# A change to a kernel

A Trainium2 kernel in Tile. Each change is traced through the code before it is run; then its result is given, and at the end why.

## The inputs

From the reference program:

~~~python
D_MODEL = 1024
BATCH = 1
SEQ = 256
DEPTH = 2
GRID_W = 64
ROPE_THETA = 10000.0
Q_BLOCK = 128
EPS = 1e-6
GQA_HEADS = 8
GQA_KV_HEADS = 2
GQA_GROUP = GQA_HEADS // GQA_KV_HEADS
GQA_HEAD_DIM = D_MODEL // 16
GQA_Q_W = GQA_HEADS * GQA_HEAD_DIM
GQA_KV_W = GQA_KV_HEADS * GQA_HEAD_DIM
MLA_HEADS = 8
MLA_NOPE_DIM = D_MODEL // 16
MLA_ROPE_DIM = D_MODEL // 32
MLA_V_DIM = D_MODEL // 16
MLA_QK_DIM = MLA_NOPE_DIM + MLA_ROPE_DIM
MLA_Q_RANK = (3 * D_MODEL) // 8
MLA_KV_RANK = D_MODEL // 4
MLA_OUT_W = MLA_HEADS * MLA_V_DIM
D_FF = 4 * D_MODEL
SPLIT_SIZES = (GQA_Q_W, GQA_KV_W, GQA_KV_W, MLA_Q_RANK, MLA_KV_RANK, MLA_ROPE_DIM, 2 * D_MODEL)
IN_W = sum(SPLIT_SIZES)
SPLIT_POINTS = [int(v) for v in np.cumsum(SPLIT_SIZES)[:-1]]
CHUNK = 64
RET_HEADS = 4
RET_DK = 64
RET_DV = 64
RET_THETA = 10000.0
DIFF_HEADS = 4
DIFF_DK = 64
DIFF_DV = 2 * DIFF_DK
ROPE_THETA_2 = 500000.0
ROPE_DIMS = DIFF_DK // 4
GLA_HEADS = 4
GLA_DK = 32
GLA_DV = 64
GLA_RANK = 16
N_GROUPS = 8
def setup_inputs(seed=0):
    out = dict(first_inputs(seed))
    for name, value in second_inputs(seed + 1).items():
        if name != "x":
            out[name + "_2"] = value
    return out
def setup_inputs(seed=0):
    import zlib
    import numpy as np
    out = dict(_drawn_inputs(seed))
    spreads = {}
    factors = {'b_mod_2': 2.992,
     'norm1_g_2': 8.0,
     'norm2_g_2': 5.113,
     'ret_norm_g_2': 8.0,
     'diff_q_g_2': 8.0,
     'diff_k_g_2': 8.0,
     'lam_q1_2': 8.0,
     'lam_k1_2': 8.0,
     'lam_q2_2': 8.0,
     'lam_k2_2': 8.0,
     'diff_sub_g_2': 8.0,
     'gla_w_a2_2': 3.653,
     'gla_b_a_2': 8.0,
     'gla_norm_g_2': 8.0,
     'router_b_2': 3.259}
    for name, (base, spread) in spreads.items():
        noise = np.random.default_rng([zlib.crc32(name.encode()), seed]).standard_normal(out[name].shape)
        drawn = base * np.exp(spread * noise) if base else spread * noise
        out[name] = jnp.asarray(drawn.astype(out[name].dtype))
    for name, factor in factors.items():
        out[name] = (out[name] * factor).astype(out[name].dtype)
    return out
~~~

## The kernel

This version passes the check below. Parts that the changes do not touch are left out, as marked.

~~~python
import math
from contextlib import ExitStack
import numpy as np
import concourse.bass as bass
import concourse.tile as tile
from concourse import mybir
from concourse._compat import with_exitstack
F = mybir.dt.float32
R = mybir.dt.float32r
BF = mybir.dt.bfloat16
I32 = mybir.dt.int32
U8 = mybir.dt.uint8
AF = mybir.ActivationFunctionType
OP = mybir.AluOpType
AX = mybir.AxisListType
PSUM = bass.MemoryType.PSUM
S, D, DEPTH, DFF = 256, 1024, 2, 4096
EPS = 1e-6
NE, NG, CAP = 32, 8, 64
NBLK = 8
# ... lines 21 to 33 left out
    def add(self, name, a):
        a = _f32(a).reshape(128, -1)
        self.cols[name] = (self.n, self.n + a.shape[1])
        self.parts.append(a)
        self.n += a.shape[1]
def _rope_axial(dim):
    half = dim // 2
    rows = S // 64
    row = np.repeat(np.arange(rows, dtype=np.float32), 64)
    col = np.tile(np.arange(64, dtype=np.float32), rows)
    inv = np.power(np.float32(10000.0), -np.arange(0, half, 2, dtype=np.float32) / np.float32(half)).astype(np.float32)
# ... lines 45 to 47 left out
    q = half // 2
    sg = np.ones(dim, np.float32)
    sg[:q] = -1
    sg[half:half + q] = -1
    tt = lambda a: a.reshape(2, 128, dim).transpose(1, 0, 2)
    return tt(c), tt(s * sg)
def constants():
# ... lines 55 to 57 left out
    b.add("ones", np.ones((128, 128)))
    b.add("tri", i[:, None] < i[None, :])
    ca, sa = _rope_axial(64)
    cb, sb = _rope_axial(32)
# ... lines 62 to 64 left out
    b.add("sinB", sb)
# ... lines 66 to 80 left out
        same = (i[:, None] // blk) == (i[None, :] // blk)
# ... lines 82 to 92 left out
    b.add("iota1", np.ones((128, 1)) * np.arange(1, 129)[None, :])
    b.add("gdesc", np.ones((128, 1)) * (8 - np.arange(8))[None, :])
    b.add("tri4", np.ones((128, 1)) * (np.arange(4)[None, :] < np.arange(4)[:, None]).reshape(1, 16))
    b.add("eidx", np.ones((128, 1)) * np.arange(32)[None, :])
    b.add("invf", np.ones((128, 1)) * _f32(INV_RET + INV_DIFF)[None, :])
# ... lines 98 to 114 left out
NROW = _n
@with_exitstack
def build(ctx, tc, I, out, cols, cols2, dbg=None):
# ... lines 118 to 120 left out
    cst = ctx.enter_context(tc.tile_pool(name="cst", bufs=1))
    big = ctx.enter_context(tc.tile_pool(name="big", bufs=1))
    wk = ctx.enter_context(tc.tile_pool(name="wk", bufs=1))
    ps = ctx.enter_context(tc.tile_pool(name="ps", bufs=1, space=PSUM))
    ctx.enter_context(tc.manual_schedule())
    def bank():
        return ps.tile([128, 512], F, name="bank", tag="bank", bufs=8)
    def mm(o, a, b, start, stop=False):
        pe.matmul(o, a, b, start=start, stop=stop, skip_group_check=True)
    def warm(n):
        p = bank()
        for _ in range(n):
            mm(p[:, :128], ident, ident, True, True)
    def small(w, dt=F, name="sm"):
        return wk.tile([128, w], dt, name=name, tag="sm%d" % w, bufs=6)
    def t2(shape=(128, 512), dt=F, name="t2"):
        return wk.tile(list(shape), dt, name=name, tag="t2", bufs=NT2)
# ... lines 138 to 141 left out
    st = {"issued": 0, "live": 0, "work": 0, "reserve": 0, "mod": 0, "due": 0, "ffn": False}
    gst = {"next": 0, "use": 0}
    tiles, when = {}, {}
    def add(name, src, k, n, split=None):
        jobs[name] = len(stream)
        stream.append((name, src, k, n, split))
    both = []
# ... lines 149 to 154 stand in the diff
                if len(both) == 2:
                    for ks, c in [(slice(a, a + TK), slice(0, n)) for a in range(0, k, TK)] if k == 8 else [
                            (slice(0, k), slice(0, 512)), *[(slice(a, a + KQ), slice(512, n)) for a in range(0, k, KQ)]]:
                        for a, b in both:
                            nc.sync.dma_start(a[:, ks, c], b[:, ks, c])
# ... lines 160 to 171 left out
    def slot(name, shape, dt=F):
        st["work"] += 1
        assert st["live"] + st["work"] <= NSLOT, (name, st)
        return big.tile(shape, dt, name=name, tag="slot", bufs=NSLOT)
    def free(n=1):
        st["work"] -= n
        pump()
    def reserve(n):
        st["reserve"] = n
        pump()
# ... lines 182 to 191 left out
    def plan():
        late = []
        for name, _, k, n, split in stream:
# ... lines 195 to 199 left out
            elif split and split != "turns":
                for kk, c0, c1 in split:
                    grans.append((name, kk, c0, c1))
    def ahead(limit):
        while gst["next"] < min(limit, len(grans)):
            name, kk, c0, c1 = grans[gst["next"]]
# ... lines 206 to 209 left out
            hi = wk.tile([128, 512], R, name="wh", tag="wh", bufs=NSPLIT)
            lo = wk.tile([128, 512], R, name="wl", tag="wl", bufs=NSPLIT)
            act.activation(hi[:, :n], src, AF.Copy)
            gt[gst["next"]] = (hi, lo)
            low.append((lo[:, :n], src, hi[:, :n].bitcast(F), gst["next"]))
            gst["next"] += 1
# ... lines 216 to 218 left out
    def low_part():
        if low:
            a, b, c, _ = low.pop(0)
            dve.tensor_tensor(a, b, c, op=OP.subtract)
    def gran(name, kk, c0):
        i = gst["use"]
        assert grans[i][:3] == (name, kk, c0), (grans[i], name, kk, c0)
        ahead(i + NSPLIT)
# ... lines 227 to 233 left out
        if st["mod"]:
            st["due"] += st["mod"]
            if st["due"] >= 1:
                st["due"] -= 1
                next(mod_gen)
# ... lines 239 to 243 left out
    def tok_part(name, kk, c0, c1, ah, al, k, outs, start, stop):
        wh, wl = gran(name, kk, c0)
        n = c1 - c0
        for t in range(2):
            mm3(outs[t], ah[:, k, t * 128:(t + 1) * 128], al[:, k, t * 128:(t + 1) * 128],
                wh[:, :n], wl[:, :n], start, stop)
    def chan_part(name, kk, c0, c1, bh, bl, k, banks, start, stop):
        wh, wl = gran(name, kk, c0)
        for c in range((c1 - c0) // 128):
            o = banks[c // 2][:, (c % 2) * 256:(c % 2) * 256 + 256]
            s = start and c % 2 == 0
            sl = slice(c * 128, (c + 1) * 128)
            mm(o, wh[:, sl], bh[:, k], s)
            mm(o, wh[:, sl], bl[:, k], False)
            mm(o, wl[:, sl], bh[:, k], False, stop)
    x = cst.tile([128, 2, D], F, name="x")
    for t in range(2):
        nc.sync.dma_start(x[:, t], I["x"][t * 128:(t + 1) * 128, :])
    C = cst.tile([128, I["cst"].shape[1]], F, name="C")
    act.dma_start(C[:, :128], I["cst"][:, :128])
    def K(name, *shape):
        a, b = cols[name]
        v = C[:, a:b]
        if len(shape) == 2:
            v = v.rearrange("p (a b) -> p a b", b=shape[1])
        return v
    sumI = K("sumI")
    ident, ones, tri = K("ident"), K("ones"), K("tri")
# ... lines 272 to 274 left out
    rows = cst.tile([128, DEPTH, NROW], F, name="rows")
    cact = cst.tile([128, 8], F, name="cact")
    def load_vec(l):
        raw = t2((128, 128), name="raw")
        pool.memset(raw, 0.0)
        for nm, w in VEC:
            o = VOFF[nm]
            if w == 1:
                for h in range(2):
                    nc.sync.dma_start(raw[o:o + 1, h * 64:h * 64 + 64], I[nm][l:l + 1, :])
                continue
            nc.sync.dma_start(raw[o:o + w, :], I[nm][l:l + 1, :].rearrange("o (r c) -> (o r) c", c=128))
# ... lines 287 to 291 left out
    def load_rows():
        for nm, w in ROWS:
            o = ROFF[nm][0]
            src = I[nm]
# ... lines 296 to 341 left out
    def rstd(ss, n, late=False):
# ... lines 343 to 350 left out
        dve.tensor_scalar(i, v.bitcast(I32), 1, None, op0=OP.logical_shift_right)
        dve.tensor_scalar(r.bitcast(I32), i, -1.0, 1597463007.0, op0=OP.mult, op1=OP.add)
        for _ in range(3):
# ... lines 354 to 361 left out
    def to_pair(hi, lo, src, scale=None):
# ... lines 363 to 369 left out
        for _ in norm_steps(*a, **kw):
            pass
    def norm_steps(src, dg, n, hi, lo, A, B=None):
# ... lines 373 to 397 left out
    def x_stats(steps=False):
        ss = small(4)
        def quarter(h, t):
            sumsq(ss[:, h * 2 + t:h * 2 + t + 1], x[:, t, h * 512:(h + 1) * 512], True)
        def total():
            s2 = small(2)
# ... lines 404 to 443 left out
    class Post:
# ... lines 445 to 447 left out
        def half(self, h):
            for t in range(2):
                sumsq(self.ss[:, h * 2 + t:h * 2 + t + 1], self.acc[t][h], True)
            for t in range(2):
                self.ag[h, t] = t2(name="ag")
                dve.tensor_tensor(self.ag[h, t], self.acc[t][h], self.gain[:, h * 512:(h + 1) * 512], op=OP.mult)
        def add(self, sq=None):
            s2 = small(2)
            pool.tensor_tensor(s2, self.ss[:, 0:2], self.ss[:, 2:4], op=OP.add)
            if sq is not None:
                pool.tensor_tensor(s2, s2, sq[1], op=OP.mult)
            r = rstd(s2, D)
            if sq is not None:
                pool.tensor_tensor(r, r, sq[0], op=OP.mult)
            for h in range(2):
                for t in range(2):
                    sl = slice(h * 512, (h + 1) * 512)
                    dve.scalar_tensor_tensor(x[:, t, sl], self.ag[h, t], r[:, t:t + 1], x[:, t, sl], op0=OP.mult, op1=OP.add)
    def next_norm(steps, n=2):
        for _ in range(n):
# ... lines 468 to 502 left out
    def rows_of(ap):
        return ap.rearrange("(p k) n -> p k n", p=128)
    def kp(ap):
# ... lines 506 to 523 left out
    def stream_first(l):
# ... lines 525 to 534 left out
        half = [(k, c, c + 512) for c in (0, 512) for k in range(4)]
# ... lines 536 to 554 left out
        nm, su = small(2), small(2)
        dve.tensor_reduce(nm, S3, axis=AX.X, op=OP.max, negate=True)
# ... lines 557 to 566 left out
    def attention(n, qk, heads_of, pair, vsrc, fill):
        Sb, PD, PT, full_, PS, cnt = {}, {}, {}, [], {}, {}
# ... lines 569 to 608 left out
    def first_layer(l):
# ... lines 610 to 618 left out
        before = next_norm(norm_steps(x_chunk, None, 8, uh, ul, V(l, "pre_mix_g") if l else put_col(st["first"])), 2 if l else 1)
# ... lines 620 to 667 left out
        def rope_a():
            act.activation(T[:, 0].rearrange("p (t c) -> p t c", t=2), Z[:, :, 0:640], AF.Square)
            ss = small(20)
# ... lines 671 to 729 left out
        w3 = lambda a, z: a.rearrange("p t (w e) -> p t w e", w=2)[:, :, :, z:z + 8]
# ... lines 731 to 742 left out
        G = slot("G", [128, 16, 256])
# ... lines 744 to 767 left out
        for _ in gate(0):
            pass
        last = gate(1)
        for _ in range(6):
            next(last)
        for _ in ra_:
# ... lines 774 to 788 left out
        for _ in last:
# ... lines 790 to 875 left out
        for _ in range(2):
# ... lines 877 to 880 left out
        for h in range(2):
            for t in range(2):
                acc[t][h] = bank()
            for k in range(8):
# ... lines 885 to 890 left out
                if h and k == 1:
                    post.half(0)
            done("wo%d_%d" % (l, h))
        free(1)
        post.half(1)
# ... lines 896 to 899 left out
        U = slot("U2", [128, 2, 8, 256], R)
        uh, ul = U[:, 0], U[:, 1]
        before = next_norm(norm_steps(x_chunk, None, 8, uh, ul, V(l, "pre_ffn_g")))
        H = slot("H", [128, 2, 2, 4, 256], R)
        def up(j):
            nm = "up%d_%d" % (l, j)
            o = [bank() for _ in range(2)]
# ... lines 907 to 911 left out
            def evac(b):
                hh = t2(name="hh")
                hi, lo = (H[:, j % 2, q, b * 2:b * 2 + 2] for q in range(2))
                return [lambda: act.activation(hh, o[b], AF.Relu), lambda: act.activation(hh, hh, AF.Square),
                        lambda: act.activation(hi, hh, AF.Copy),
                        lambda: dve.tensor_tensor(lo, hh, hi.bitcast(F), op=OP.subtract)]
# ... lines 918 to 920 left out
        rsq = (small(2), small(2))
# ... lines 922 to 929 left out
        acc = [[bank() for _ in range(2)] for _ in range(2)]
        post = Post(acc, gain)
        for j in range(8):
            if j == 6 and l:
                reserve(5)
# ... lines 935 to 938 left out
            for k, h in ([(k, h) for h in range(2) for k in range(4)] if j == 7 else [(k, h) for k in range(4) for h in range(2)]):
                tok_part("dn%d_%d" % (l, j), k, h * 512, h * 512 + 512, H[:, j % 2, 0], H[:, j % 2, 1], k,
                         [acc[0][h], acc[1][h]], j == 0 and k == 0, j == 7 and k == 3)
                if j == 7 and h and k == 0:
                    post.half(0)
            done("dn%d_%d" % (l, j))
        free(2)
        post.half(1)
# ... lines 947 to 949 left out
    C2W = I["cst2"].shape[1]
    router = cst.tile([128, 8, NE], F, name="router")
    rbias = cst.tile([128, NE], F, name="rbias")
    wa2 = cst.tile([16, 2, 128], F, name="wa2")
    pos_i = cst.tile([128, 2], I32, name="pos_i")
    def load_second():
        nc.sync.dma_start(router, kp(I["router_w_2"]))
        nc.sync.dma_start(g2run, I["norm2_g_2"].rearrange("l (p k) -> p l k", p=128))
        nc.sync.dma_start(rbias, I["router_b_2"][None, :].to_broadcast([128, NE]))
        nc.sync.dma_start(wa2, I["gla_w_a2_2"].rearrange("l r c -> r l c"))
        nc.sync.dma_start(pos_i, I["positions_2"].rearrange("o (t p) -> p (o t)", p=128))
# ... lines 961 to 966 left out
    def tables():
# ... lines 968 to 973 left out
        posf = small(2)
# ... lines 975 to 978 left out
        for t in range(2):
            dve.tensor_scalar(ang[:, t * NF:(t + 1) * NF], K("invf"), posf[:, t:t + 1], None, op0=OP.mult)
        yield
        dve.tensor_scalar(k, ang, 1.0 / tp, MAGIC, op0=OP.mult, op1=OP.add)
        dve.tensor_scalar(k, k, MAGIC, None, op0=OP.subtract)
        dve.tensor_scalar(kh, k, 1.0 / 2048.0, MAGIC, op0=OP.mult, op1=OP.add)
        dve.tensor_scalar(kh, kh, MAGIC, 2048.0, op0=OP.subtract, op1=OP.mult)
        dve.tensor_tensor(kl, k, kh, op=OP.subtract)
        yield
        src = ang
        for kk, p_ in ((kh, p1), (kl, p1), (kh, p2), (kl, p2), (k, p3)):
            dve.scalar_tensor_tensor(r, kk, -p_, src, op0=OP.mult, op1=OP.add)
            src = r
            yield
        dve.tensor_scalar(kh, r, math.pi / 2, None, op0=OP.add)
        dve.tensor_scalar(kl, kh, math.pi, -tp, op0=OP.is_gt, op1=OP.mult)
        dve.tensor_tensor(kh, kh, kl, op=OP.add)
        dve.tensor_scalar(kh, kh, lim, -lim, op0=OP.min, op1=OP.max)
        yield
        for cmp_, edge in ((OP.is_gt, math.pi), (OP.is_lt, -math.pi)):
            dve.tensor_scalar(kl, r, edge, -math.copysign(tp, edge), op0=cmp_, op1=OP.mult)
            dve.tensor_tensor(r, r, kl, op=OP.add)
            yield
# ... lines 1002 to 1005 left out
        for ct, sn, a, w in ((cosR, sinR, 0, 32), (cosD, sinD, 32, 8)):
            for h in range(2):
                dve.tensor_copy(ct[:, :, h * w:(h + 1) * w], k3[:, :, a:a + w])
                dve.tensor_scalar(sn[:, :, h * w:(h + 1) * w], u3[:, :, a:a + w], 1.0 if h else -1.0, None, op0=OP.mult)
                yield
        for l in range(DEPTH):
            li = 0.8 - 0.6 * math.exp(-0.3 * l)
            pr, sm, ex = t2((128, 2, 64), name="pr"), small(2), small(2)
            for i, (a, b) in enumerate((("lam_q1_2", "lam_k1_2"), ("lam_q2_2", "lam_k2_2"))):
                dve.tensor_tensor(pr[:, i], RW(l, a), RW(l, b), op=OP.mult)
            dve.tensor_reduce(sm, pr, axis=AX.X, op=OP.add)
            act.activation(ex, sm, AF.Exp)
            dve.tensor_tensor(neglam[l], ex[:, 1:2], ex[:, 0:1], op=OP.subtract)
            dve.tensor_scalar(neglam[l], neglam[l], -li, None, op0=OP.add)
            yield
# ... lines 1021 to 1023 left out
    def stream_second(l):
        w = kp(I["w_in_2"][l])
        add("H%d" % l, w[:, :, 3072:3344], 8, 272, full(8, 272))
        add("G%d" % l, w[:, :, 2560:3072], 8, 512, full(8, 512))
        for nm, a in (("D1", 1024), ("D2", 1536), ("D3", 2048), ("R1", 0), ("R2", 512)):
            add("%s_%d" % (nm, l), w[:, :, a:a + 512], 8, 512, full(8, 512))
        for h in range(2):
            add("out%d_%d" % (l, h), kp(I["w_out_2"][l])[:, :, h * 512:(h + 1) * 512], 8, 512, "out")
# ... lines 1032 to 1038 stand in the diff
            sq, ss = t2((128, g * e), name="sq"), small(g)
            act.activation(sq, src, AF.Square)
            dve.tensor_reduce(ss, sq.rearrange("p (g e) -> p g e", e=e), axis=AX.X, op=OP.add)
            if over is None:
                hold["r"] = rstd(ss, e)
                return
            ee, r = small(g), small(g)
            pool.tensor_tensor(ee, over, over, op=OP.mult)
            pool.tensor_scalar(ee, ee, EPS, None, op0=OP.mult)
            pool.tensor_scalar(r, ss, 1.0 / e, None, op0=OP.mult)
# ... lines 1049 to 1066 left out
    def second_mix(l):
        reserve(6)
        ms = lambda i: modc[l][:, i * 8:i * 8 + 8]
        c2 = slot("c2", [128, C2W + 224 + 1536 + 128])
        act.dma_start(c2[:, :C2W], I["cst2"])
# ... lines 1072 to 1076 left out
        GB = slot("GB", [128, 4096])
# ... lines 1078 to 1082 left out
        act.dma_start(GB[:, 2560:2560 + 896], I["m8"])
        DA = slot("DA", [128, 4096])
# ... lines 1085 to 1087 left out
        a1 = small(8)
        dve.scalar_tensor_tensor(a1, ms(1), 1.0, V(l, "norm1_g_2"), op0=OP.add, op1=OP.mult)
        HT = slot("HT", [128, 2, 8, 256], R)
        hh, hl = HT[:, 0], HT[:, 1]
        before = next_norm(norm_steps(x_hat(DA[:, :2048].rearrange("p (t e) -> p t e", t=2)), None, 8, hh, hl, a1, ms(0)))
        oa, ob = bank(), bank()
        for k in range(8):
            before(k)
            wh, wl = gran("H%d" % l, k, 0)
            mm(oa[:, :256], wh[:, 0:128], hh[:, k], k == 0)
            mm(oa[:, :256], wh[:, 0:128], hl[:, k], False)
            mm(oa[:, :256], wl[:, 0:128], hh[:, k], False, k == 7)
            for t in range(2):
                q = slice(t * 128, (t + 1) * 128)
                mm3(ob[:, t * 256:(t + 1) * 256], hh[:, k, q], hl[:, k, q], wh[:, 16:272], wl[:, 16:272], k == 0 and t == 0, k == 7)
# ... lines 1103 to 1108 left out
        gcol = [small(1), small(1)]
        for s_, nm in enumerate(("diff_q_g_2", "diff_k_g_2")):
# ... lines 1111 to 1114 left out
            pool.tensor_scalar(gcol[s_], V(l, nm), 1.0, K2("norot"), op0=OP.subtract, op1=OP.mult)
# ... lines 1116 to 1118 left out
        for k in range(8):
            wh, wl = gran("G%d" % l, k, 0)
            for c in range(2):
                o = oa[:, c * 256:(c + 1) * 256]
                sl = slice(c * 128, (c + 1) * 128)
                mm(o, wh[:, sl], hh[:, k], k == 0 and c == 0)
                mm(o, wh[:, sl], hl[:, k], False)
                mm(o, wl[:, sl], hh[:, k], False, k == 7)
            for t in range(2):
                q = slice(t * 128, (t + 1) * 128)
                mm3(ob[:, t * 256:(t + 1) * 256], hh[:, k, q], hl[:, k, q], wh[:, 256:512], wl[:, 256:512], k == 0 and t == 0, k == 7)
# ... lines 1130 to 1148 left out
        MX = slot("MX", [128, 4096])
# ... lines 1150 to 1153 left out
        for t in range(2):
            tk = slice(t * 128, (t + 1) * 128)
# ... lines 1156 to 1160 left out
        sgate = wk.tile([128, 2, 512], F, name="sgate", tag="brow", bufs=1)
        def proj(nm, evac):
            o = [bank() for _ in range(2)]
            for k in range(8):
                tok_part(nm, k, 0, 512, hh, hl, k, o, k == 0, k == 7)
                yield
            done(nm)
            later(*evac(o))
        def qk_evac(s):
            def f(o):
                ss, hold_ = small(16), {}
                v4 = QK[:, s].rearrange("p t (g e) -> p t g e", e=64)
                def squares(t):
                    sq = t2(name="sq")
                    act.activation(sq, o[t], AF.Square)
                    dve.tensor_reduce(ss[:, t * 8:(t + 1) * 8], sq.rearrange("p (g e) -> p g e", e=64), axis=AX.X, op=OP.add)
# ... lines 1177 to 1188 left out
        for _ in proj("D1_%d" % l, qk_evac(0)):
# ... lines 1190 to 1316 left out
        def ret_t(t):
# ... lines 1318 to 1321 left out
            tk = slice(t * 128, (t + 1) * 128)
# ... lines 1323 to 1344 left out
        def d_soft(v, n, first_sum):
            nm, su = small(2), small(1)
            dve.tensor_reduce(nm, v, axis=AX.X, op=OP.max, negate=True)
            P = t2((128, 2, 256), name="P")
            for j, s_ in enumerate((first_sum, su)):
                act.activation(P[:, j, :n], v[:, j], AF.Exp, bias=nm[:, j:j + 1], accum_out=s_)
            return P, first_sum, su, n
        def d_join(P, su0, su1, n):
            r = small(1)
# ... lines 1354 to 1361 left out
        sums = [small(4) for _ in range(2)]
        turned = None
        for i in range(nu + 4):
# ... lines 1365 to 1385 left out
            if a is not None:
                if h % 2 == 0:
                    oD.append(bank())
                for tt in range(2):
                    od = oD[0][:, tt * 256 + h % 2 * 128:tt * 256 + h % 2 * 128 + 128]
                    hs = slice(h * 128, (h + 1) * 128)
# ... lines 1392 to 1407 left out
        for _ in rr_:
            pass
        free(1)
# ... lines 1411 to 1416 left out
        for a in range(2):
            w0, w1 = Ws[a]
            for j in range(2):
                h = 2 * a + j
                e = slice(h * 64, (h + 1) * 64)
# ... lines 1422 to 1432 left out
        free(2)
        to_mt(4)
        g1 = bcast_row(ms(2))
        a2, an = small(8, name="a2"), small(8, name="an")
        ra = t2((128, 8, NE), name="ra")
        dve.scalar_tensor_tensor(a2, modr[:, l, 1], 1.0, g2run[:, l], op0=OP.add, op1=OP.mult)
        dve.scalar_tensor_tensor(an, ms(4), 1.0, V(l, "norm2_g_2"), op0=OP.add, op1=OP.mult)
        pool.tensor_tensor(ra, router, an[:, :, None].to_broadcast([128, 8, NE]), op=OP.mult)
# ... lines 1441 to 1445 left out
        for h in range(2):
            out_part(h, OUT_ORDER[3])
            done("out%d_%d" % (l, h))
            sl = slice(h * 512, (h + 1) * 512)
            for t in range(2):
                tmp = t2(name="pn")
                dve.tensor_tensor(tmp, out_o[h][t], g1[:, sl], op=OP.mult)
                (dve if h else pool).tensor_tensor(x[:, t, sl], x[:, t, sl], tmp, op=OP.add)
# ... lines 1454 to 1490 stand in the diff
        xT = [t2((128, 2, 256), name="xT") for _ in range(4)]
        steps = x_stats(True)
        def turn(k0, on_act):
            p = bank()
# ... lines 1495 to 1512 left out
        for k in range(8):
            mm(p[:, :NE], ms(3)[:, k:k + 1].to_broadcast([128, 128]), router[:, k], k == 0, k == 7)
        rb = small(32, name="rb")
# ... lines 1516 to 1524 left out
        dve.tensor_copy(rb, p[:, :NE])
        def quarter(tag, dt=F):
            return wk.tile([128, 512], dt, name="q" + tag, tag=tag, bufs=NSPLIT)
        p = lo_
        warm(WARM)
        B64 = lambda nm: wk.tile([128, 64], F, name=nm, tag="rt64", bufs=8)
        sc, bi = B64("sc"), B64("bi")
        th = B64("th")
# ... lines 1533 to 1535 left out
        xr = [[wk.tile([128, 4, 128], F, name="xr", tag=("macc", "wh")[h], bufs=(NACC, NSPLIT)[h]) for h in range(2)] for t in range(2)]
# ... lines 1537 to 1539 left out
        dve.scalar_tensor_tensor(bi.rearrange("p (t e) -> p t e", t=2), th.rearrange("p (t e) -> p t e", t=2), 0.5,
                                 rbias[:, None, :].to_broadcast([128, 2, NE]), op0=OP.mult, op1=OP.add)
        pool.tensor_scalar(sc, th, 0.5, 0.5, op0=OP.mult, op1=OP.add)
        b4 = bi.rearrange("p (g u w) -> p g u w", u=2, w=2)
        mx, s2 = small(32, name="mx").rearrange("p (g u) -> p g u", u=2), small(32, name="s2").rearrange("p (g u) -> p g u", u=2)
        dve.tensor_tensor(mx, b4[:, :, :, 0], b4[:, :, :, 1], op=OP.max)
        dve.tensor_tensor(s2, b4[:, :, :, 0], b4[:, :, :, 1], op=OP.add)
        gs, g2, gs_m = small(16), small(16), small(2)
        dve.tensor_tensor(gs, mx[:, :, 0], mx[:, :, 1], op=OP.add)
        dve.tensor_tensor(g2, s2[:, :, 0], s2[:, :, 1], op=OP.max)
        dve.tensor_tensor(gs, gs, g2, op=OP.max)
        v3 = lambda a: a.rearrange("p (t g) -> p t g", t=2)
        dve.tensor_reduce(gs_m, v3(gs), axis=AX.X, op=OP.max)
        dve.tensor_tensor(v3(gs), v3(gs), gs_m[:, :, None].to_broadcast([128, 2, NG]), op=OP.is_equal)
        dve.tensor_tensor(v3(gs), v3(gs), K("gdesc")[:, None, :].to_broadcast([128, 2, NG]), op=OP.mult)
        dve.tensor_reduce(gs_m, v3(gs), axis=AX.X, op=OP.max)
        dve.tensor_tensor(v3(gs), v3(gs), gs_m[:, :, None].to_broadcast([128, 2, NG]), op=OP.is_equal)
        gsel = gs
        tb, v4 = B64("tb"), small(8)
        dve.tensor_tensor(tb.rearrange("p (g e) -> p g e", e=4), bi.rearrange("p (g e) -> p g e", e=4),
                          gsel[:, :, None].to_broadcast([128, 16, 4]), op=OP.mult)
        dve.tensor_reduce(v4, tb.rearrange("p (t g e) -> p t e g", t=2, e=4), axis=AX.X, op=OP.add)
# ... lines 1562 to 1564 left out
        gtm, eqm, rank = small(32, name="mx"), small(32, name="s2"), small(8)
        q4 = lambda a: a.rearrange("p (t i j) -> p t i j", t=2, i=4)
        dve.tensor_tensor(q4(gtm), vj, vi, op=OP.is_gt)
        dve.tensor_tensor(q4(eqm), vj, vi, op=OP.is_equal)
        dve.tensor_tensor(eqm.rearrange("p (t c) -> p t c", t=2), eqm.rearrange("p (t c) -> p t c", t=2),
                          K("tri4")[:, None, :].to_broadcast([128, 2, 16]), op=OP.mult)
        dve.tensor_tensor(gtm, gtm, eqm, op=OP.add)
        dve.tensor_reduce(rank, gtm.rearrange("p (i j) -> p i j", j=4), axis=AX.X, op=OP.add)
        dve.tensor_scalar(rank, rank, 1.5, None, op0=OP.is_lt)
        sel, wgt, den, rd = B64("sel"), B64("wgt"), small(2), small(2)
# ... lines 1575 to 1578 left out
        w3 = lambda a: a.rearrange("p (t e) -> p t e", t=2)
        dve.tensor_reduce(den, w3(wgt), axis=AX.X, op=OP.add)
        dve.reciprocal(rd, den)
        dve.tensor_tensor(w3(wgt), w3(wgt), rd[:, :, None].to_broadcast([128, 2, NE]), op=OP.mult)
        p = bank()
        mm(p[:, 0:64], tri, sel, True)
        mm(p[:, 32:64], ones, sel[:, 0:32], False, True)
        plc, cnt = B64("plc"), small(32, name="cnt")
        dve.scalar_tensor_tensor(plc, p[:, 0:64], 1.0, sel, op0=OP.add, op1=OP.mult)
        p = bank()
        mm(p[:, 0:32], ones, sel[:, 0:32], True)
        mm(p[:, 0:32], ones, sel[:, 32:64], False, True)
        act.activation(cnt, p[:, 0:32], AF.Copy)
        dump("wgt%d" % l, wgt)
        dump("plc%d" % l, plc)
# ... lines 1594 to 1607 stand in the diff
            hg = []
            for k0 in (0, 4):
                p = bank()
                h_ = quarter("wh").rearrange("p (k s) -> p k s", k=4)
                hg += [h_[:, k] for k in range(4)]
                for k in range(k0, k0 + 4):
                    o = p[:, (k - k0) * 128:(k - k0 + 1) * 128]
                    for t in range(2):
                        mm(o, xr[t][k // 4][:, k % 4], oh[:, t], t == 0, t == 1)
                for k in range(k0, k0 + 4):
                    o = p[:, (k - k0) * 128:(k - k0 + 1) * 128]
                    if k % 2:
                        dve.tensor_scalar(hg[k], o, a2[:, k:k + 1], b2[:, k:k + 1], op0=OP.mult, op1=OP.add)
                    else:
                        act.activation(hg[k], o, AF.Identity, scale=a2[:, k:k + 1], bias=b2[:, k:k + 1])
# ... lines 1623 to 1625 left out
            for t in range(2):
                pe.transpose(p[:, t * 128:(t + 1) * 128], oh[:, t], ident)
            for t in range(2):
                mm(p[:, 256:257], og[:, t], ones[:, 0:1], t == 0, t == 1)
            oT, gp = t2((128, 2, 128), R, name="oT"), small(1)
            act.activation(oT, p[:, :256].rearrange("p (t q) -> p t q", t=2), AF.Copy)
            dve.tensor_copy(gp, p[:, 256:257])
            return hg, (oT, gp)
        def evac_y(py, gp, last=False):
            y = [(quarter("wl", R), quarter("wl", R)) for _ in range(2)]
            for h in range(2):
                if last:
                    s = t2(name="yg")
                    dve.scalar_tensor_tensor(s, py[h], gp, g2_[:, h * 512:(h + 1) * 512], op0=OP.mult, op1=OP.mult)
                    to_pair(*y[h], s)
                else:
                    to_pair(*y[h], py[h], gp)
            return y
        acc = []
        def combine(i, oT, y):
            if not acc:
                acc.extend([bank(), bank()] for _ in range(2))
            for h in range(2):
                sl = slice(h * 512, (h + 1) * 512)
                for t in range(2):
                    c = acc[t][h] if i < NE // 2 - 1 else bank()
                    mm(c, oT[:, t], y[h][0], i in (0, NE // 2 - 1))
                    mm(c, oT[:, t], y[h][1], False)
                    if i < NE // 2 - 1:
                        continue
                    dve.tensor_tensor(x[:, t, sl], x[:, t, sl], c, op=OP.add)
# ... lines 1657 to 1668 stand in the diff
                    dve.tensor_scalar(og[:, t], iota1[:, :64][:, None, :].to_broadcast([128, 2, 64]), cur[:, 0, t:t + 1],
                                      cur[:, 1, t:t + 1], op0=OP.is_equal, op1=OP.mult)
                two_i = t2((128, 64), name="two_i")
                dve.tensor_tensor(two_i, ident[:, 0:64], ident[:, 64:128], op=OP.add)
                p = bank()
                hg = t2((128, 8, 64), name="hgp")
                for k in range(8):
                    for t in range(2):
                        mm(p[:, k * 64:(k + 1) * 64], xr[t][k // 4][:, k % 4], oh[:, t], t == 0, t == 1)
                for k in range(8):
                    o = p[:, k * 64:(k + 1) * 64]
                    if k % 2:
                        dve.tensor_scalar(hg[:, k], o, a2[:, k:k + 1], b2[:, k:k + 1], op0=OP.mult, op1=OP.add)
                    else:
                        act.activation(hg[:, k], o, AF.Identity, scale=a2[:, k:k + 1], bias=b2[:, k:k + 1])
                p = bank()
                for t in range(2):
# ... lines 1686 to 1705 stand in the diff
                p = bank()
                for j, a in enumerate((gs_, us_)):
                    for k in range(4):
                        mm(p[:, j * 256 + k * 64:j * 256 + k * 64 + 64], a[:, k::4], two_i, True, True)
                sg, uT = t2((128, 256), name="sg"), t2((128, 4, 64), name="uT")
# ... lines 1711 to 1729 stand in the diff
            ea, eb = 2 * i, 2 * i + 1
            last = i == NE // 2 - 1
            def two(nm, n, lhs, outs):
                ta, tb_ = tiles["e%s%d_%d" % (nm, l, ea)], tiles["e%s%d_%d" % (nm, l, eb)]
                order = [(k, hf) for k in range(n) for hf in range(len(outs))]
                for k, hf in sorted(order, key=lambda v: v[1]) if last else order:
                    c, o = slice(hf * 512, (hf + 1) * 512), outs[hf]
                    mm(o[0:64], lhs[k][:, 0:64], ta[:, k, c], k == 0, k == n - 1)
# ... lines 1738 to 1751 stand in the diff
            if pend is not None:
                combine(*pend)
            if last:
                for t in range(2):
                    for h in range(2):
                        sl = slice(h * 512, (h + 1) * 512)
# ... lines 1758 to 1763 stand in the diff
            for a in (0, 256) if last else (0,):
                sl = slice(a, a + 256 if last else 512)
                dve.tensor_tensor(u_[:, sl], sg[:, sl], pu[:, sl], op=OP.mult)
            def turn_u(n=1):
                for a in range(0, 4, 4 // n):
                    b = a + 4 // n
                    p = bank()
                    for k in range(a, b):
                        pe.transpose(p[:, k * 128:(k + 1) * 128], u_[:, k * 128:(k + 1) * 128] if last else u_[:, k::4], ident)
                    v = p[:, a * 128:b * 128].rearrange("p (k s) -> p k s", s=128)
                    if a:
                        dve.tensor_copy(uT[:, a:b], v)
                    else:
                        act.activation(uT[:, a:b], v, AF.Copy)
            if last:
                turn_u(2)
                nxt = None, None
            else:
# ... lines 1782 to 1789 stand in the diff
            h2, oT = nxt
        combine(*pend)
        dump("xo%d" % l, x)
    for l in range(DEPTH):
# ... lines 1794 to 1797 left out
    st["first"] = load_col(I["pre_mix_g"][0:1, :])
    reserve(5)
# ... lines 1800 to 1803 left out
    for _ in side.pop():
        pass
# ... lines 1806 to 1809 left out
NSLOT = 8
KQ = 2
TK = 4
TURNS = "gud"
# ... lines 1814 to 1820 stand in the diff
        "w_branch_a", "w_branch_b", "w_o", "w_ffn_up", "w_ffn_down", "pre_mix_g", "post_mix_g", "pre_ffn_g",
        "post_ffn_g", "c_2", "positions_2", "w_mod_2", "b_mod_2", "norm1_g_2", "norm2_g_2", "w_in_2",
        "ret_norm_g_2", "diff_q_g_2", "diff_k_g_2", "lam_q1_2", "lam_k1_2", "lam_q2_2", "lam_k2_2",
        "diff_sub_g_2", "gla_w_a2_2", "gla_b_a_2", "gla_norm_g_2", "w_out_2", "router_w_2", "router_b_2",
        "w_gate_2", "w_up_2", "w_down_2"]
# ... lines 1826 to 1842 left out
~~~

## The check

Each version is built for the chip and then run in the instruction-level simulator with its race detector on. The run must end, and the outputs must be finite and agree with the reference within bounds. A version can fail by a data race, a semaphore race, a deadlock, NaN or inf, wrong values, a read of memory that it has not written, or a refusal by the build. The simulator fills memory that was never written with NaN and refuses most reads of bytes that still belong to an earlier tile. Tile gives a tile its slot at its first write; tiles of one tag take their slots in the order in which the code first writes them, while other ready work may be reordered; a deadlock over slots is found when the kernel is built.

## Change 1, to the kernel above

~~~diff
--- before.py
+++ after.py
@@ -149,6 +149,8 @@
     def pump():
         while st["issued"] < len(stream) and st["live"] + max(st["work"], st["reserve"]) < NSLOT:
             name, src, k, n, split = stream[st["issued"]]
+            if callable(src):
+                src = src()
             t = big.tile([128, k, n], F, name="w_" + name, tag="slot", bufs=NSLOT)
             if split == "turns":
                 both.append((t, src))
@@ -1032,7 +1034,15 @@
         for i in range(NE // 2):
             for nm, src, k, n in (("g", I["w_gate_2"], 8, 512), ("u", I["w_up_2"], 8, 512), ("d", I["w_down_2"], 4, 1024)):
                 for e in (2 * i, 2 * i + 1):
-                    add("e%s%d_%d" % (nm, l, e), (kp if nm == "d" and i == NE // 2 - 1 else rows_of)(src[l, e]), k, n, "turns" if nm in TURNS and i == NE // 2 - 1 else None)
+                    rows = "o (k p) n -> p (o k) n" if nm == "d" and i == NE // 2 - 1 else "o (p k) n -> p (o k) n"
+                    def of(e=e, nm=nm, src=src, rows=rows):
+                        if e < FIXED:
+                            return src[l, e:e + 1].rearrange(rows, p=128)
+                        if nm == "g":
+                            who[l, e] = nc.sync.value_load(listed[l][0][0:1, e - FIXED:e - FIXED + 1], min_val=0, max_val=NE - 1)
+                        return src[l, bass.ds(who[l, e], 1)].rearrange(rows, p=128)
+                    add("e%s%d_%d" % (nm, l, e), of, k, n, "turns" if nm in TURNS and i == NE // 2 - 1 else None)
+    listed, who = {}, {}
     def head_norm(src, g, e, gate, dest, over=None):
         y, hold = t2((128, g, e), name="y"), {}
         def squares():
@@ -1454,37 +1464,41 @@
         free(2)
         dump("xm%d" % l, x)
     route_ahead = {}
-    def list_past(cnt, pl3, wg3, nblk_i, eid_i, ov):
-        e2, run_ = small(32, name="mx"), small(32, name="run")
-        ss = [small(32, name="sb") for _ in range(3)]
-        for j in range(3):
-            dve.tensor_scalar(ss[j], cnt, CAP * (j + 1) + 0.5, None, op0=OP.is_gt)
-        dve.tensor_tensor(e2, ss[0], ss[1], op=OP.add)
-        dve.tensor_tensor(e2, e2, ss[2], op=OP.add)
-        dve.tensor_tensor_scan(run_, e2, ones[:, :32], 0.0, op0=OP.add, op1=OP.mult)
-        dve.tensor_copy(nblk_i, run_[:, 31:32])
-        dve.tensor_tensor(run_, run_, e2, op=OP.subtract)
-        idx = K("iota1")[:, :NBLK][:, :, None].to_broadcast([128, NBLK, NE])
-        o = [t2((128, NBLK, NE), name="o%d" % j) for j in range(3)]
-        for j in range(3):
-            dve.scalar_tensor_tensor(ss[j], run_, j + 1.0, ss[j], op0=OP.add, op1=OP.mult)
-            dve.tensor_tensor(o[j], ss[j][:, None, :].to_broadcast([128, NBLK, NE]), idx, op=OP.is_equal)
-        o1, o2 = o[0], t2((128, NBLK, NE), name="ow")
-        bs, eid = small(8), small(8)
-        dve.scalar_tensor_tensor(o2, o[1], 2.0, o1, op0=OP.mult, op1=OP.add)
-        dve.scalar_tensor_tensor(o2, o[2], 3.0, o2, op0=OP.mult, op1=OP.add)
-        dve.tensor_reduce(bs, o2, axis=AX.X, op=OP.add)
-        dve.tensor_scalar(bs, bs, float(CAP), None, op0=OP.mult)
-        dve.tensor_tensor(o1, o1, o[1], op=OP.add)
-        dve.tensor_tensor(o1, o1, o[2], op=OP.add)
-        dve.tensor_tensor(o2, o1, K("eidx")[:, None, :].to_broadcast([128, NBLK, NE]), op=OP.mult)
-        dve.tensor_reduce(eid, o2, axis=AX.X, op=OP.add)
-        dve.tensor_copy(eid_i, eid)
-        for t in range(2):
-            for j, src in enumerate((pl3, wg3)):
-                dve.tensor_tensor(o2, o1, src[:, t][:, None, :].to_broadcast([128, NBLK, NE]), op=OP.mult)
-                dve.tensor_reduce(ov[:, j, t], o2, axis=AX.X, op=OP.add)
-            dve.tensor_tensor(ov[:, 0, t], ov[:, 0, t], bs, op=OP.subtract)
+    def list_turns(cnt, pl3, wg3, nblk_i, eid_i, plI, wgI):
+        n, run_, off = small(32, name="mx"), small(32, name="run"), small(32, name="s2")
+        sb = small(32, name="sb")
+        dve.tensor_scalar(off, K("eidx"), FIXED - 0.5, None, op0=OP.is_gt)
+        dve.scalar_tensor_tensor(n, cnt, 0.5, off, op0=OP.is_gt, op1=OP.mult)
+        for j in range(1, 4):
+            dve.scalar_tensor_tensor(n, cnt, CAP * j + 0.5, n, op0=OP.is_gt, op1=OP.add)
+        dve.tensor_tensor_scan(run_, n, ones[:, :32], 0.0, op0=OP.add, op1=OP.mult)
+        dve.tensor_scalar(sb[:, 0:1], run_[:, 31:32], float(FIXED - NE), 0.0, op0=OP.add, op1=OP.max)
+        dve.tensor_copy(nblk_i, sb[:, 0:1])
+        dve.tensor_tensor(run_, run_, n, op=OP.subtract)
+        yield
+        for a in (0, 16):
+            J = slice(a, a + 16)
+            tl = lambda nm: t2((128, 16, NE), name=nm)
+            by = lambda v: v[:, None, :].to_broadcast([128, 16, NE])
+            d, o, m = tl("d"), tl("o"), tl("m")
+            dve.tensor_tensor(d, K("iota1")[:, J][:, :, None].to_broadcast([128, 16, NE]), by(run_), op=OP.subtract)
+            dve.tensor_tensor(m, d, by(n), op=OP.is_le)
+            dve.scalar_tensor_tensor(o, d, 0.5, m, op0=OP.is_gt, op1=OP.mult)
+            yield
+            bs, eid = small(16), small(16)
+            dve.tensor_tensor(m, o, by(K("eidx")), op=OP.mult)
+            dve.tensor_reduce(eid, m, axis=AX.X, op=OP.add)
+            dve.tensor_copy(eid_i[:, J], eid)
+            dve.tensor_tensor(d, d, by(off), op=OP.subtract)
+            dve.tensor_tensor(d, d, o, op=OP.mult)
+            dve.tensor_reduce(bs, d, axis=AX.X, op=OP.add)
+            yield
+            for t in range(2):
+                for dst_, src in ((plI, pl3), (wgI, wg3)):
+                    dve.tensor_tensor(m, o, by(src[:, t]), op=OP.mult)
+                    dve.tensor_reduce(dst_[:, t, J], m, axis=AX.X, op=OP.add)
+                dve.scalar_tensor_tensor(plI[:, t, J], bs, -float(CAP), plI[:, t, J], op0=OP.mult, op1=OP.add)
+                yield
     def second_moe(l):
         ms = lambda i: modc[l][:, i * 8:i * 8 + 8]
         a2, b2, ra = route_ahead[l]
@@ -1594,14 +1608,17 @@
         iota1 = K("iota1")
         pl3, wg3 = w3(plc), w3(wgt)
         nblk_i = wk.tile([128, 1], I32, name="nblk_i", tag="nblk", bufs=1)
-        eid_i = wk.tile([128, NBLK], I32, name="eid_i", tag="eidi", bufs=1)
-        ov = wk.tile([128, 2, 2, NBLK], F, name="ov", tag="ov", bufs=1)
+        eid_i = wk.tile([128, NE], I32, name="eid_i", tag="eidi", bufs=1)
+        plI, wgI = w3(B64("plI")), w3(B64("wgI"))
+        listed[l] = (eid_i, plI, wgI)
+        turns = list_turns(cnt, pl3, wg3, nblk_i, eid_i, plI, wgI)
         def hot(i):
-            A = slice(2 * i, 2 * i + 2)
+            A = slice(2 * i, 2 * i + 2) if i < FIXED // 2 else slice(2 * i - FIXED, 2 * i - FIXED + 2)
+            pl, wg = (pl3, wg3) if i < FIXED // 2 else (plI, wgI)
             oh, og = t2((128, 2, 2, 64), name="oh"), t2((128, 2, 2, 64), name="ohg")
             dve.tensor_tensor(oh, iota1[:, :64][:, None, None, :].to_broadcast([128, 2, 2, 64]),
-                              pl3[:, :, A][:, :, :, None].to_broadcast([128, 2, 2, 64]), op=OP.is_equal)
-            pool.tensor_tensor(og, oh, wg3[:, :, A][:, :, :, None].to_broadcast([128, 2, 2, 64]), op=OP.mult)
+                              pl[:, :, A][:, :, :, None].to_broadcast([128, 2, 2, 64]), op=OP.is_equal)
+            pool.tensor_tensor(og, oh, wg[:, :, A][:, :, :, None].to_broadcast([128, 2, 2, 64]), op=OP.mult)
             oh, og = [z.rearrange("p t e s -> p t (e s)") for z in (oh, og)]
             return oh, og
         def place(oh, og, between=None):
@@ -1657,12 +1674,15 @@
                     if l == DEPTH - 1:
                         (act if t else nc.sync).dma_start(out[t * 128:(t + 1) * 128, sl], x[:, t, sl])
         def past_places():
-            OV = [slot("OV", [128, 2, 2048]) for _ in range(2)]
             nblk = nc.values_load(nblk_i[0:1, 0:1], min_val=0, max_val=NBLK - 1)
-            with tc.For_i(0, nblk, 1) as iv:
-                e = nc.sync.value_load(eid_i[0:1, bass.ds(iv, 1)], min_val=0, max_val=NE - 1)
+            with tc.If(nblk > 0):
+                with tc.For_i(0, nblk, 1) as iv:
+                    block(iv + (NE - FIXED))
+        def block(at):
+                e = pool.value_load(eid_i[0:1, bass.ds(at, 1)], min_val=0, max_val=NE - 1)
                 cur = wk.tile([128, 2, 2], F, name="cur", tag="cur", bufs=1)
-                dve.tensor_copy(cur, ov[:, :, :, bass.ds(iv, 1)].rearrange("p j t o -> p j (t o)"))
+                for j, v in enumerate((plI, wgI)):
+                    dve.tensor_copy(cur[:, j, :, None], v[:, :, bass.ds(at, 1)])
                 oh, og = t2((128, 2, 64), name="oh"), t2((128, 2, 2, 64), name="ohg")
                 for t in range(2):
                     dve.tensor_scalar(oh[:, t], iota1[:, :64], cur[:, 0, t:t + 1], None, op0=OP.is_equal)
@@ -1686,20 +1706,14 @@
                     pe.transpose(p[:, t * 128:(t + 1) * 128], og[:, t].rearrange("p j s -> p (j s)"), ident)
                 oT = t2((128, 2, 128), name="oT")
                 act.activation(oT, p[:, :256].rearrange("p (t q) -> p t q", t=2), AF.Copy)
-                cnt_ = [0]
-                def half(src, j, k, n):
-                    b = OV[cnt_[0] % 4 // 2][:, cnt_[0] % 2].rearrange("p (k n) -> p k n", n=n)
-                    cnt_[0] += 1
-                    w = src[l, bass.ds(e, 1)].rearrange("o (p k) n -> p (o k) n", p=128)
-                    nc.sync.dma_start(b, w[:, j * k:(j + 1) * k, :])
+                def part(src, k, c):
+                    b = t2(name="wp")
+                    pool.dma_start(b, src[l, bass.ds(e, 1)].rearrange("o (p k) n -> p (o k) n", p=128)[:, k, c * 512:(c + 1) * 512])
                     return b
                 pg, pu = bank(), bank()
                 for src, o in ((I["w_gate_2"], pg), (I["w_up_2"], pu)):
-                    for j in range(2):
-                        b = half(src, j, 4, 512)
-                        for k in (0, 2):
-                            mm(o[0:64], hg[:, j * 4 + k], b[:, k], j == 0 and k == 0, j == 1 and k == 2)
-                            mm(o[64:128], hg[:, j * 4 + k + 1], b[:, k + 1], j == 0 and k == 0, j == 1 and k == 2)
+                    for k in range(8):
+                        mm(o[0:64] if k % 2 == 0 else o[64:128], hg[:, k], part(src, k, 0), k < 2, k > 5)
                 gs_, us_ = t2(name="gs_"), t2(name="us_")
                 act.activation(gs_, pg, AF.Copy)
                 dve.tensor_copy(us_, pu)
@@ -1711,19 +1725,15 @@
                 act.activation(sg, p[:, :256], AF.Silu)
                 dve.tensor_tensor(uT, sg.rearrange("p (k s) -> p k s", k=4), p[:, 256:].rearrange("p (k s) -> p k s", k=4), op=OP.mult)
                 py = [bank(), bank()]
-                for j in range(2):
-                    b = half(I["w_down_2"], j, 2, 1024)
-                    for k in range(2):
-                        for h in range(2):
-                            mm(py[h][h * 64:(h + 1) * 64], uT[:, j * 2 + k], b[:, k, h * 512:(h + 1) * 512], j == 0 and k == 0, j == 1 and k == 1)
+                for k in range(4):
+                    for h in range(2):
+                        mm(py[h][h * 64:(h + 1) * 64], uT[:, k], part(I["w_down_2"], k, h), k == 0, k == 3)
                 y = quarter("wl")
                 act.activation(y[0:64], py[0][0:64], AF.Copy)
                 dve.tensor_copy(y[64:128], py[1][64:128])
                 for h in range(2):
                     for t in range(2):
                         mm(acc[t][h], oT[h * 64:(h + 1) * 64, t], y[h * 64:(h + 1) * 64], False)
-            reserve(0)
-            free(2)
         h2, oT = place(*hot(0))
         pend = None
         for i in range(NE // 2):
@@ -1738,14 +1748,15 @@
                     mm(o[64:128], lhs[k][:, 64:128], tb_[:, k, c], k == 0, k == n - 1)
                 done("e%s%d_%d" % (nm, l, ea))
                 done("e%s%d_%d" % (nm, l, eb))
-            if i == PAST:
+            if last:
                 combine(*pend)
                 pend = None
                 past_places()
             pg, pu = bank(), bank()
             two("g", 8, h2, [pg])
             if i == 0:
-                list_past(cnt, pl3, wg3, nblk_i, eid_i, ov)
+                for _ in range(3):
+                    next(turns)
                 g2_ = bcast_row(ms(5))
             sg = t2(name="sg")
             act.activation(sg, pg, AF.Silu)
@@ -1758,6 +1769,12 @@
                         tmp = t2(name="pn")
                         dve.tensor_tensor(tmp, acc[t][h], g2_[:, sl], op=OP.mult)
                         pool.tensor_tensor(x[:, t, sl], x[:, t, sl], tmp, op=OP.add)
+            if i == 1:
+                for _ in range(5):
+                    next(turns)
+            if i == 2:
+                for _ in turns:
+                    pass
             spots = None if last else hot(i + 1)
             two("u", 8, h2, [pu])
             u_, uT = t2(name="u_"), t2((128, 4, 128), name="uT")
@@ -1782,8 +1799,6 @@
                 nxt = place(*spots, turn_u)
             py = [bank(), bank()]
             two("d", 4, [uT[:, k] for k in range(4)], py)
-            if i == PAST - 2:
-                reserve(2)
             if i == NE // 2 - 2:
                 reserve(4)
             pend = (i, oT[0], evac_y(py, oT[1], last))
@@ -1814,7 +1829,7 @@
 WARM = 20
 LAG = 1
 MT6 = 9
-PAST = 8
+FIXED = 8
 NT2 = 10
 NSPLIT = 4
 _INS = ["x", "w_in", "b_gate", "q_norm_g", "k_norm_g", "q_a_norm_g", "kv_a_norm_g", "w_q_up", "w_kv_up",
~~~

### Trace

1. The diff in order.
 - `pump`: a callable `src` is resolved when its weight tile is issued.
 - `stream_second`: expert sources become closures. From e = 8 on they use a register read from `eid_i` on sync, kept in `who`.
 - `list_past` becomes the generator `list_turns`: tags sm32, sm16, t2.
 - `second_moe`: `eid_i` grows from 8 to 32 words, `ov` goes, and `plI`, `wgI` join tag rt64.
 - `hot` picks columns from `pl3` or `plI`.
 - `past_places`: an `If` around the loop, `block(at)`, loads on the pool queue into t2 tiles. The two slots and their `reserve` calls go.
 - The overflow loop moves from i = 8 to i = 15, and the generator is stepped at i = 0, 1, 2.

2. The closures. `l` is the argument of `stream_second`, and the rest are bound as defaults, so no late binding occurs. `rows` is `(k p)` only for the last pair's down weights, as `kp` was, and otherwise `(p k)`. With o of size 1, `p (o k) n` gives [128,8,512] or [128,4,1024], the shape of `t`. `both.append((t, src))` follows the call, so the last pair stores an access pattern. Within one expert g precedes u and d, so `who[l, e]` exists at its later reads.

3. Could sync read `eid_i` before it is written? Each pair streams six tiles, so gate 8 is stream entry 24. The issue test needs live < 8, hence 24 - done < 8, so done is at least 17. After i = 0 and 1, done is 12. At i = 2 the gate pair makes 14, up 16, and the first down tile 17. `if i == 2: for _ in turns` stands before `two("u", ...)`. Larger work or reserve only delays the load. All columns are thus written in program order before the first `value_load`, and Tile supplies the DVE to sync wait. Entry 95 needs done 88, reached after up at i = 14, so no `who` value has to cross the loop at i = 15.

4. Could that wait on sync close a cycle? It waits for DVE work at i = 0 or 1, and the expert tiles that this work stands behind are issued ahead on the same queue. The list reads only `cnt`, `plc`, `wgt` and constants. No cycle.

5. Generator step count. The first `next` ends after `run_`, the second after `o`, the third after `bs`. At i = 1 five steps are: a = 0 t = 0, a = 0 t = 1, a = 16 `o`, a = 16 `bs`, a = 16 t = 0. At i = 2 t = 1 is finished. `hot(4)`, the first reader of `plI`, runs at i = 3. Both halves and both t fill all 64 columns.

6. Arithmetic. `off` is 1 for e ≥ 8. `n` is (cnt > 0.5)·off plus one for each of 64, 128, 192 exceeded. Position 1 to 32 minus the exclusive sum gives `d`; `o` marks 1 ≤ d ≤ n. Take e = 9 with 70 tokens: n = 2, `d - off` is 0 then 1, so places are shifted by 0 then 64. Take e = 3 with 70 tokens: n = 1, `d - 0` = 1, shift 64, and the first 64 places come from fixed turn 3. Unfilled positions give id 0, place 0, weight 0; `iota1` begins at 1, so nothing matches. Unselected tokens have place 0 or negative.

7. Bounds. 512 assignments give at most 7 extra blocks, so at most 24 + 7 = 31 positions of 32. `nblk` = max(total - 24, 0) ≤ 7, within NBLK - 1. `at` starts at 24 and reaches 30; even a bound of 31 fits. `hot(15)` reads columns 22:24, and the loop starts at 24, so none is skipped or doubled.

8. Tag rt64, 8 buffers. Printed tiles are `sc, bi, th, tb, sel, wgt, plc`, then `plI, wgI`: nine. Can the ninth get a slot? `sc`, `bi` and `tb` belong to routing and have no printed reader after the list begins; `pl3` and `wg3` hold only `plc` and `wgt`. Lines 1575 to 1578 are left out but precede `plc`. Slots come free before `plI` is first written. Layer 1 begins after layer 0's readers are traced.

9. Tag sm32, 6 buffers: `cnt, n, run_, off, sb` make five during the list, fewer than the old six. Tag sm16 holds `bs` and `eid`, with `gs` and `g2` past.

10. Tag t2, 10 buffers. At i = 0 the carried list tiles are `o` and `m`; beside them stand both `oT`, `oh`, `ohg`, `u_`, `uT`: eight. Just after the list steps `d`, `o`, `m`, `oT`, `sg` are five. At i = 1 `a = 16` writes three new ones once the old `o`, `m` have had their last reads. In `block`, at the weight loads, `hgp`, `two_i`, that block's `oT` and the outer `oT` are live, four, later `gs_`, `us_`, `sg`, `uT`; `wp` tiles recycle through the rest. The full count depends partly on left-out lines 1623 to 1625.

11. `block` engines. `pool.value_load` gives `e` on the queue that issues `pool.dma_start`, so the register and its user agree. The load moves [128,512] fp32 with no cast. The GPSIMD page forbids PSUM to that engine; `wp` is SBUF. `at` is used by DVE too, from the loop's own counter, and `nblk` is loaded for all engines. `cur[:, j, :, None]` is [128,2,1], matching the slice.

12. Matmuls in `block`. Even k writes partitions 0:64, odd k 64:128; start at k = 0 and 1, stop at 6 and 7. The Trainium skill's PSUM page says `first_mm` clears bits in the bank only over written quadrants, so the k = 1 start leaves the even half's bits. `py` starts at k = 0 in separate banks. Row mapping `(p k)` for down matches `a[:, k::4]`.

13. Accumulation. At i = 15 `combine(*pend)` adds turn 14 to `acc`, then `pend = None`; the loop adds with start False on bits set at i = 0; only after does `tmp` read `acc`. `combine` with i = 15 uses fresh banks. Banks: four `acc` plus at most `pg, pu` and one or two more in `block`, within 8. The `wl` tiles of turn 14 are read by that combine before `quarter("wl")` inside the loop.

14. The removed `reserve(2)`, `reserve(0)`, `free(2)` went with two `OV` slots that are gone, so the work count stays balanced. `reserve(4)` at i = 14 remains. An earlier reserve value set in left-out lines could only delay issues.

15. Forecast. No printed line gives a fault. The riskiest access is sync's `value_load` of `eid_i` at prefetch time, closed by the `if i == 2` exhaustion before the 17th `done`. The remaining risk is in register handling by the builder and in unprinted slot users. The version should pass.

Verdict before the run: it passes the check (chance of passing: 77 in 100).

### Result

The version deadlocked.

~~~text
DeadlockException: Deadlock detected!
Tile oh_12482 (needed by I-12457, BassTileConditionalBlock from kernel.py::1678) is waiting for a slot of tag 't2' of pool 'wk' (bufs=10); only 1 of that tag's slots is held (by oT_12401), but this control-flow block can't start until as many are free as its body uses.
If the tiles on a line above must be live at the same time, raise bufs= for their tag or give some of them another tag.
  line 1854, in kernel: with tile.TileContext(nc) as tc:
~~~

## Trying a fix

The message names tag t2 (bufs=10), body tile `oh_12482` and one outside holder, `oT_12401`, so nine slots are free and the control-flow block needs ten. The holder is likely turn 15's `oT`, placed at i = 14 and read after `past_places()`. Without weight loads, `block` writes nine t2 tiles: `oh, ohg, two_i, hgp, oT, gs_, us_, sg, uT`. They fit beside it. The change added `b = t2(name="wp")`, 16 loads for gate and up and 8 for down, which can spread over the tenth slot; it cannot be freed before the block starts. The loads need another tag. All four wl slots are released when `combine(*pend)` has read turn 14's `y`, and have the same 512 fp32 columns. Raising NT2 would need SBUF that no printed line shows.

~~~diff
--- before.py
+++ after.py
@@ -1708,5 +1708,5 @@
                 act.activation(oT, p[:, :256].rearrange("p (t q) -> p t q", t=2), AF.Copy)
                 def part(src, k, c):
-                    b = t2(name="wp")
+                    b = quarter("wl")
                     pool.dma_start(b, src[l, bass.ds(e, 1)].rearrange("o (p k) n -> p (o k) n", p=128)[:, k, c * 512:(c + 1) * 512])
                     return b
~~~

The body keeps nine t2 tiles beside the outer `oT`, exactly ten. Its 24 loads and `y` rotate through four wl slots, each load read by one matmul, and no outer wl tile is live after the combine. SBUF size is unchanged. The risk is a fault that the deadlock hid: register loads on sync, the loop nested in `If`, or the pool queue's waits. The nine-tile body already fitted at i = 8, which weighs for a pass. Chance of passing: 76 in 100.

The patched version passed the check.

The pass confirms that taking `wp` out of tag `t2` ends the shortage, and that the four `wl` slots serve the loads and `y`. For the check this cures the fault; the patched version was not run on a chip. It gives up room for loads ahead, since they rotate over four slots where `t2` has ten. Giving the outer `oT` a tag of its own is another place to mend, which no run tested.

## Why change 1 failed

The rule comes from the message: a control-flow block whose body uses none of the tiles of a tag held across it starts only when as many slots of that tag are free as its body uses. They must be there when it starts; a tile carried past the block, like the outer `oT`, keeps its slot throughout. Before the change, the weights in the body used the two `OV` slots of tag `slot`, so the body wrote nine `t2` tiles, which take nine slots at most and fit beside that `oT`. Nine is a count of tiles; no message prints how many slots that body uses.

On a chip. The build stops while the instructions are being ordered, so no program exists and nothing reaches a chip.

The trace in hindsight. Step 10 went wrong: "`wp` tiles recycle through the rest". It took slots inside the block to be handed on tile by tile, as in straight code, and never asked what the `If` and `For_i` need at entry. It listed the outer `oT` as live but did not set it against the slots that the whole body can take. It then pointed at left-out lines, though the printed body suffices. Step 14 treated the removal of the `OV` slots only as a balance of work counts, and did not ask which tag took over their weights. Step 10's four live tiles at the weight loads are right for liveness, but that was the wrong measure. Its count at i = 0 is not affected, since no control-flow block stands there. Step 15 then said "No printed line gives a fault", which is false. The patched version changes only the tag of `wp`.

To carry over. When a tile inside a Tile `If` or `For_i` body moves to another tag, add the slots that the body uses of that tag to those held across the block by tiles that the body does not use, and compare with `bufs`. The number of the body's tiles of that tag is a safe upper bound, not always the need itself: the patched version passes with seven `bank` tiles beside the four of `acc` in eight slots. A count of the tiles live at one point inside the body can be too low, since the block waits for as many slots as its whole body uses.
